# A change to a kernel

A Trainium2 kernel in raw Bass. Each change is traced through the code before it is run; then its result is given, and at the end why.

## The inputs

From the reference program:

~~~python
D_MODEL = 1024
BATCH = 1
SEQ = 512
DEPTH = 1
CHUNK = 64
QBLK = 128
A_QBLK = CHUNK
HEAD_DIM = 64
A_HEADS = 8
A_DIM = A_HEADS * HEAD_DIM
IDX_HEADS = 8
IDX_DIM = 64
TOPK_MAX = 256
B_HEADS = 8
B_DIM = B_HEADS * HEAD_DIM
C_HEADS = 4
C_HEAD_DIM = 128
C_DIM = C_HEADS * C_HEAD_DIM
N_MEM = 256
N_BRANCH = 3
D_FF = ((8 * D_MODEL // 3 + 255) // 256) * 256
REL_BUCKETS = 32
REL_MAX_DIST = 128
EPS = 1e-6
SPLIT_SIZES = (A_DIM, A_DIM, A_DIM, IDX_HEADS * IDX_DIM, IDX_DIM, IDX_HEADS,
               B_DIM, B_DIM, B_DIM, C_DIM, N_BRANCH * D_MODEL)
N_IN = sum(SPLIT_SIZES)
DEPTH_2 = 2
N_A = DEPTH_2 // 2
N_B = DEPTH_2 - N_A
PLE_DIM = 256
ROPE_THETA = 10000.0
A_HEADS_2 = 4
A_DQK = 128
A_DV = 256
A_QK = A_HEADS_2 * A_DQK
A_VW = A_HEADS_2 * A_DV
A_CONV = 4
A_CHUNK = 64
A_COLS = 2 * A_QK + 3 * A_VW + 2 * A_HEADS_2
B_KV_HEADS = 4
B_HD = 128
DILATED_GROUPS = ((128, 1), (512, 4), (2048, 16))
B_GROUPS = len(DILATED_GROUPS)
B_QW = B_GROUPS * B_KV_HEADS * B_HD
def setup_inputs(seed=0):
    out = dict(first_inputs(seed))
    for name, value in second_inputs(seed + 1).items():
        if name != "x":
            out[name + "_2"] = value
    return out
def setup_inputs(seed=0):
    import zlib
    import numpy as np
    out = dict(_drawn_inputs(seed))
    spreads = {}
    factors = {'b_gate': 8.0,
     'g_mem': 8.0,
     'g_mix_post': 3.319,
     'g_ffn_pre': 3.147,
     'g_ffn_post': 4.719,
     'hnorm_a_2': 3.598,
     'norm_kv_2': 8.0,
     'knorm_2': 8.0,
     'norm_b_2': 8.0,
     'qnorm_b_2': 8.0,
     'ple_norm_2': 7.307}
    for name, (base, spread) in spreads.items():
        noise = np.random.default_rng([zlib.crc32(name.encode()), seed]).standard_normal(out[name].shape)
        drawn = base * np.exp(spread * noise) if base else spread * noise
        out[name] = __import__('jax').numpy.asarray(drawn.astype(out[name].dtype))
    for name, factor in factors.items():
        out[name] = (out[name] * factor).astype(out[name].dtype)
    return out
~~~

## The kernel

This version passes the check below. Parts that the changes do not touch are left out, as marked.

~~~python
from contextlib import ExitStack
import math
import numpy as np
import concourse.bass as bass
from concourse import mybir
F32 = mybir.dt.float32
F32R = mybir.dt.float32r
ALU = mybir.AluOpType
ACT = mybir.ActivationFunctionType
AX_X = mybir.AxisListType.X
ds = bass.ds
P = 128
S = 512
# ... lines 14 to 23 left out
BUCKETS = 32
SPAN = 640
# ... lines 26 to 69 left out
    if _name in GROUPS:
        GROUP_NO[_name] = _n
        _n += GROUPS[_name]
V_GAIN = {n: 8 * i for i, n in enumerate(["x", "mem", "ffn", "a2", "kv3", "b3", "g0", "g1"])}
V_BGATE, V_CONV, V_HEAD, V_ROWS = 64, 88, 120, 128
SQ = {n: i for i, n in enumerate(["ident", "ntri", "nones", "bmask", "mmask", "adm"])}
TILE_AT = [0, 512, 1024, 896]
TILE_N = [512, 384, 256, 128]
PACK = 1280
ROW_AT = [0, 128, 384, 768]
def constants():
    p, f = np.arange(P)[:, None], np.arange(P)[None, :]
    sq = np.zeros((P, len(SQ), P), np.float32)
    sq[:, SQ["ident"]] = p == f
    sq[:, SQ["ntri"]] = -1.0 * (p >= f)
    sq[:, SQ["nones"]] = -1.0
    sq[:, SQ["bmask"]] = p < f
    sq[:, SQ["mmask"]] = np.where(p <= f, 0.0, NEG)
    sq[:, SQ["adm"]] = np.where((p < 64) & (f >= 64), FILL, 0.0)
    rel = (np.arange(SPAN) - 511).astype(np.int32)
    n = np.abs(rel)
    ratio = np.log(np.maximum(n, 1).astype(np.float32) / np.float32(8)) / np.float32(math.log(16)) * np.float32(8)
    large = np.minimum(8 + ratio.astype(np.float32).astype(np.int32), 15)
    bucket = np.where(rel > 0, 16, 0) + np.where(n < 8, n, large)
    onehot = (np.arange(BUCKETS)[:, None] == bucket[None, ::-1]).astype(np.float32)
    inv = np.float32(10000.0) ** (-np.arange(0, 128, 2, dtype=np.float32) / np.float32(128))
    ang = np.arange(S, dtype=np.float32)[:, None] * inv[None, :]
    rope = np.stack([np.cos(ang), np.sin(ang)], 1).astype(np.float32)
    q, k = p, np.arange(4 * P)[None, :] - 3 * P
    dil = np.zeros((P, 256 + 512 + 512), np.float32)
    dist = q - k
# ... lines 101 to 111 stand in the diff
LAG_T, LAG_OUT = 3, 4
BESIDE_C = [("iq", 0, 0, 5), ("iq", 1, 5, 8), ("aqk", 0, 13, 7)]
BESIDE_A = [("bqk", s, 8 * s, 8) for s in range(4)]
SCORE_STEPS = [6, 7, 8, 9, 10, 11, 14, 15, 16, 17, 18, 19]
IK_W = 72
def in_step(beside, step):
    return [(stage, s, b, k) for stage, s, first, steps in beside for b in range(2) for k in range(KD)
            if first + (KD * b + k) * steps // (2 * KD) == step]
def slabs_begun(beside, step):
    return [p[:2] for p in in_step(beside, step - 1) if p[2:] == (0, 0)]
def slabs_finished(beside, step):
    return [p[:2] for p in in_step(beside, step - 1) if p[2:] == (1, KD - 1)]
def score_pairs(step):
    return [(j, j // 3, 1 + j % 3) for j, at_step in enumerate(SCORE_STEPS) if at_step == step]
def score_bank(j):
    return 2 if j < 6 else 0
def word_of(u):
    return 4 * (u % 4)
def at(base, i, o, unroll=2):
    return base + o + unroll * i, (base + o) % 2, (base + o) // 2 + unroll // 2 * i
def over_slabs(eng, stage, body, first=0, count=None, unroll=2):
    n = COUNT[stage] - first if count is None else count
    full = n // unroll if n > unroll else 0
    if full:
        with eng.Fori(0, full) as i:
            for s in range(unroll):
                body(i, first + s, first + s + unroll * i)
    for s in range(full * unroll, n):
        body(0, first + s, first + s)
def build(nc, A):
    ctx = ExitStack()
    with ctx:
        _program(nc, A, ctx)
def _program(nc, A, ctx):
    SB0 = 16512
    ARENA = 115
    def place(name, kib, words, dtype=F32, parts=P):
        return nc.alloc_sbuf_tensor_at(name, [parts, words], dtype, offset=SB0 + int(kib * 1024))
    def arena(name, kib, words, dtype=F32, parts=P):
        return place(name, ARENA + kib, words, dtype, parts)
    def sem(name):
        return ctx.enter_context(nc.semaphore(name))
    resid = place("resid", 0, NT * D)
    R3 = resid[:].rearrange("p (t d) -> p t d", t=NT)
    raw = place("raw", 16, 2 * SLAB)
    w_hi = place("w_hi", 32, 2 * SLAB, F32R)
    w_lo = place("w_lo", 48, 2 * SLAB, F32R)
    h_hi = place("h_hi", 64, KD * S, F32R)
    h_lo = place("h_lo", 80, KD * S, F32R)
# ... lines 161 to 167 stand in the diff
    def small(name, words):
        t = place(name, SMALL[0], words)
        SMALL[0] += -(-words * 4 // 32) * 32 / 1024
        assert SMALL[0] <= ARENA
        return t
    NN = len(NORMS)
    sumsq = small("sumsq", NN * NT * 4)
    meansq = small("meansq", NN * NT)
    rstd = small("rstd", NN * NT)
    half_neg = small("half_neg", 16)
    iw = small("iw", NT * 8)
    negmax = small("negmax", 16)
    total = small("total", 16)
    inverse = small("inverse", 16)
    gate_bias = small("gate_bias", 2)
    a_col = small("a_col", 16)
    em_col = small("em_col", 16)
    den = small("den", 16)
    den_inv = small("den_inv", 16)
    head_ss = small("head_ss", 16)
    head_ms = small("head_ms", 16)
    head_rs = small("head_rs", 16)
    top8 = small("top8", 24)
    def const(name):
        return sq[:, SQ[name] * P:(SQ[name] + 1) * P]
    ROW = NT * D
    junk = arena("junk", 88, D)
    xs = arena("xs", 0, ROW)
    xs_mem = arena("xs_mem", 40, 2 * D)
    mem_rows = arena("mem_rows", 32, 2 * D)
# ... lines 198 to 207 left out
    bqkT = arena("bqkT", 16, 8 * S)
    yb_hi, yb_lo = arena("yb_hi", 16, 4 * S, F32R), arena("yb_lo", 24, 4 * S, F32R)
    bv = arena("bv", 64, NT * HALF)
    stick_a = [arena(f"stick_a{n}", k, PACK) for n, k in enumerate((72, 82, 48, 53))]
    sp_raw, sp_hi, sp_lo = arena("sp_raw", 77, PACK), arena("sp_hi", 87, PACK, F32R), arena("sp_lo", 58, PACK, F32R)
    sums_r = place("sums_r", 103.5, 2 * P, F32R)
    aqkT = arena("aqkT", 32, 8 * S)
    ya_hi, ya_lo = arena("ya_hi", 32, 4 * S, F32R), arena("ya_lo", 40, 4 * S, F32R)
    av = arena("av", 58, NT * HALF)
    onehot = arena("onehot", 54, SPAN, parts=BUCKETS)
    rel_sb = arena("rel_sb", 57, 8, parts=BUCKETS)
    bias_row = arena("bias_row", 60, SPAN, parts=8)
    bias = arena("bias", 66, 8 * S)
    offset = [arena(f"offset{a}", 53 + 2 * a, S) for a in range(2)]
    prob = [arena(f"prob{a}", 82 + 2 * a, S) for a in range(4)]
    probT = [place(f"probT{a}", 99.5 + 2 * a, S) for a in range(2)]
    merged_hi, merged_lo = arena("merged_hi", 48, KD * S, F32R), arena("merged_lo", 64, KD * S, F32R)
    gate = [arena(f"gate{a}", 80 + 2 * a, S) for a in range(2)]
    term, summed = arena("term", 84, S), arena("summed", 86, S)
    rows_out = arena("rows_out", 0, ROW)
    f_hi, f_lo = arena("f_hi", 0, NF * S, F32R), arena("f_lo", 44, NF * S, F32R)
    ff_sig, ff_prod = arena("ff_sig", 88, S), arena("ff_prod", 90, S)
    y_hi, y_lo = [ya_hi, yb_hi, yc_hi], [ya_lo, yb_lo, yc_lo]
    qk2T = arena("qk2T", 0, KD * S)
    V1W = 257
    v1 = arena("v1", 16, NT * 4 * V1W)
    o2, z2 = arena("o2", 33, ROW), arena("z2", 49, ROW)
    conv = [arena(f"conv{a}", 65 + 2 * a, S) for a in range(2)]
    convsig = [arena(f"convsig{a}", 69 + 2 * a, S) for a in range(2)]
    decay = [arena("decay0", 65, PACK), place("decay1", 80, PACK)]
# ... lines 238 to 243 stand in the diff
    pT_hi, pT_lo = place("pT_hi", 68, 2 * S, F32R), place("pT_lo", 72, 2 * S, F32R)
    hk_hi, hk_lo = arena("hk_hi", 0, KD * S, F32R), arena("hk_lo", 16, KD * S, F32R)
    xs_b = arena("xs_b", 48, ROW)
    k3, v3 = arena("k3", 40, NT * HALF), arena("v3", 32, NT * HALF)
    k3T, z3T = arena("k3T", 24, 4 * S), arena("z3T", 40, 4 * S)
    q3 = [arena(f"q3{g}", 48 + 8 * g, NT * HALF) for g in range(3)]
    q3T = arena("q3T", 0, 12 * S)
    rope_gc, rope_gs = arena("rope_gc", 72, NT * P), arena("rope_gs", 74, NT * P)
    rope_u = [arena("rope_u0", 76, HALF), arena("rope_u1", 82, HALF)]
    rope_sq = arena("rope_sq", 84, NT * HALF)
    p_rows2 = arena("p_rows2", 78, NT * 256)
    pT2_hi, pT2_lo = arena("pT2_hi", 48, 2 * S, F32R), arena("pT2_lo", 52, 2 * S, F32R)
    prob3 = [arena(f"prob3{a}", 64 + 6 * a, 3 * S) for a in range(4)]
    prob3T = [place(f"prob3T{a}", 80 + 2 * a, S) for a in range(2)]
    prob_y = place("prob_y", 84, S)
    y3_hi, y3_lo = place("y3_hi", 64, 4 * S, F32R), place("y3_lo", 72, 4 * S, F32R)
# ... lines 260 to 269 stand in the diff
    raw_init = sem("raw_init")
    t_done, t_hi, t_lo = sem("transposed"), sem("transposed_hi"), sem("transposed_lo")
    n_sq, n_ms, n_rs, n_xs = sem("norm_sumsq"), sem("norm_meansq"), sem("norm_rstd"), sem("norm_scaled")
    r_tile, r_cols, tile_done = sem("resid_tile_updated"), sem("resid_cols_updated"), sem("whole_tile_done")
    chain_v, chain_a = sem("vector_chain"), sem("scalar_chain")
    col_made, bias_mm, bias_row_made = sem("col_made"), sem("bias_mm"), sem("bias_row_made")
    x_mm, x_relu, x_acc = sem("index_mm"), sem("index_relu"), sem("index_acc")
    at_log, at_neg, at_exp, at_norm = sem("logits"), sem("logits_negated"), sem("exponents"), sem("probs")
    at_tr, at_trc, at_out, at_hi, at_lo = (sem(n) for n in ("probs_T", "probs_T_copied", "attn_out", "attn_hi", "attn_lo"))
    selected = sem("selected")
    sums_made, st_sl = sem("sums_constants"), sem("stick_sp_lo")
    at_y = sem("attn_bank_read")
    mask_made, offset_made = sem("masks_made"), sem("offset_made")
    st_z, st_ln, st_sp, st_r, st_a, st_am, st_pv, st_hi, st_lo = (sem(n) for n in (
        "stick_z", "stick_ln", "stick_sp", "stick_r", "stick_a", "stick_masked", "stick_pv", "stick_hi", "stick_lo"))
    cv, cv_sig = sem("conv_done"), sem("conv_sig")
    merge_step, ffn_step = sem("merge_step"), sem("ffn_step")
    lo_merged, lo_ffn, cv_mul = sem("merged_lo_made"), sem("ffn_lo_made"), sem("conv_first_silu")
    iw_T, iw_made = sem("index_weights_T"), sem("index_weights")
    m_abs, m_rows, m_colT, m_cols = (sem(n) for n in ("gate_rows_ln", "gate_rows", "gate_cols_T", "gate_cols"))
    m_s, m_e, m_em, m_w, m_out, m_h, m_ss, m_ms, m_rs, m_y = (sem(n) for n in (
        "mlstm_s", "mlstm_decay", "mlstm_masked", "mlstm_w", "mlstm_out", "mlstm_h", "mlstm_ss", "mlstm_ms", "mlstm_rs", "mlstm_y"))
    v1_ones = sem("v1_ones")
    rp_pow = sem("rope_k_pow")
    rp_sq, rp_ms, rp_rs, rp_done, rp_T, rp_Tc = (sem(n) for n in (
        "rope_squares", "rope_ms", "rope_rs", "rope_done", "rope_T", "rope_T_copied"))
    w_sum = sem("window_sums")
    iq_lo = sem("first_index_query_lo")
    seam_lo, rows_made = sem("seam_slab_lo_piece"), sem("projected_rows_gained")
    first_lo = sem("first_slabs_lo")
    out_done = sem("out_done")
# ... lines 301 to 310 left out
    def diagonals(buf):
        return [buf[:, 0:1024].rearrange("p (t c) -> p t c", t=2)[:, :, 0:P],
                buf[:, TILE_AT[3]:TILE_AT[3] + 2 * P].rearrange("p (t c) -> p t c", t=2)]
# ... lines 314 to 319 left out
    def _(sp):
        for t in range(2):
            sp.dma_start(mem_rows[:, t * D:(t + 1) * D], A["mem"][t * P:(t + 1) * P, :]).then_inc(ld_mem[t], 16)
        sp.dma_start(sq[:], A["c_sq"]).then_inc(ld_const, 16)
# ... lines 324 to 409 left out
    def _(pool):
# ... lines 411 to 515 left out
        for h in range(4):
            pool.wait_ge(m_e, h + 1)
            keep_causal(decay[h % 2], m_em, False)
# ... lines 519 to 557 left out
    def _(pe):
        def mm(out, lhsT, rhs, start, stop, **kw):
            return pe.matmul(out, lhsT, rhs, start=start, stop=stop, **kw)
        def mm3(out, l_hi, l_lo, r_hi, r_lo, start, stop):
            mm(out, l_hi, r_hi, start, False)
            mm(out, l_hi, r_lo, False, False)
            return mm(out, l_lo, r_hi, False, stop)
# ... lines 565 to 617 left out
        def gemm_T(stage, x_hi, x_lo, kt=KD, tok=S, first=0, count=None, after=None, whole=True):
# ... lines 619 to 630 left out
        def gemm_wide(stage, c, x_hi, x_lo, half, kt=KD, ready=None, bank_free=None, between=None, after_tile=None):
# ... lines 632 to 654 left out
        def gemm_rows(stage, x_hi, x_lo, kt=KD, tok=S, width=256, first=0, count=None, after=None, between=None, whole=True):
# ... lines 656 to 676 left out
        mm(banks[0:8, 2, 0:512], rel_sb[:], onehot[:, 0:512], True, True)
        mm(banks[0:8, 3, 0:SPAN - 512], rel_sb[:], onehot[:, 512:SPAN], True, True).then_inc(bias_mm, 1)
# ... lines 679 to 725 left out
        for step in range(16 + LAG_OUT):
            if step < 16:
                h, t = divmod(step, 4)
                attn_logits(U_C + step, lambda u: mm(banks[:, 4 + u % 2, 0:N_MEM], cqT[:, h * S + t * P:h * S + (t + 1) * P],
# ... lines 730 to 733 left out
            if step >= LAG_OUT:
# ... lines 735 to 741 left out
                for m in range(2):
                    ins = mm(banks[:, 7, t * P:(t + 1) * P], mv[:, m * HALF + h * P:m * HALF + (h + 1) * P],
# ... lines 744 to 750 left out
            for j, pair, t in score_pairs(step):
# ... lines 752 to 755 left out
                for b in range(2):
                    rows = slice(64 * b, 64 * b + 64)
                    mm(banks[:, score_bank(j) + b, 0:(t + 1) * P], iqT[rows, pair * S + t * P:pair * S + (t + 1) * P],
# ... lines 759 to 767 left out
        def pair_logits(n):
            pe.wait_ge(at_neg, U_A + n)
            for m in (n, n + 1):
# ... lines 771 to 773 left out
                mm(banks[:, 4 + m % 2, 0:w], aqkT[rows, (h // 2) * S + t * P:(h // 2) * S + (t + 1) * P],
                   aqkT[rows, (4 + h // 2) * S:(4 + h // 2) * S + w], True, True).then_inc(at_log, 1)
        def pair_outputs(n):
# ... lines 777 to 780 left out
            for kt in range(t + 1):
                for b in range(2):
                    h = 2 * pair + b
                    ins = mm(banks[64 * b:64 * b + 64, 7, t * P:(t + 1) * P], av[:, kt * HALF + h * 64:kt * HALF + (h + 1) * 64],
# ... lines 785 to 805 left out
        def stick_tiles(h):
            return [flat[:, stick_at(h) + TILE_AT[kt]:stick_at(h) + TILE_AT[kt] + TILE_N[kt]] for kt in range(NT)]
        def stick_z_mm(h, tiles):
            rows = slice(64 * (h % 2), 64 * (h % 2) + 64)
            for kt in tiles:
                ins = mm(stick_tiles(h)[kt], bqkT[rows, (4 + h // 2) * S + kt * P:(4 + h // 2) * S + (kt + 1) * P],
                         bqkT[rows, (h // 2) * S + kt * P:(h // 2 + 1) * S], kt != 3, False, skip_group_check=True)
            ins.then_inc(st_z, 1)
        def stick_sums(h, part, pairs):
            for jt, kt in pairs:
                off = (kt - jt) * P
                ins = mm(stick_tiles(h)[jt][:, off:], sums_r[:, 0:P] if jt == kt else sums_r[:, P:2 * P],
                         part[:, TILE_AT[kt]:TILE_AT[kt] + TILE_N[kt]], False, part is sp_lo and kt == NT - 1, skip_group_check=True)
            return ins
        def stick_pair(p):
# ... lines 821 to 823 left out
            for kt in range(NT):
                for b in range(2):
                    h = 2 * p + b
                    ins = mm(banks[64 * b:64 * b + 64, p % 2, kt * P:], bv[:, kt * HALF + h * 64:kt * HALF + (h + 1) * 64],
                             stick_a[h % 4][:, TILE_AT[kt]:TILE_AT[kt] + TILE_N[kt]], kt == 0, kt == NT - 1, skip_group_check=True)
# ... lines 829 to 938 left out
                              k == 0, k == KD - 1)
            ins.then_inc(slab_used, 1)
        slots = [(BASE["ffn_in"] + s) % 2 for s in range(2)]
        in_turn = [(0, 0), (1, 0), (0, 4), (1, 4)]
        by_halves("ffn", [(2 * slots[s], 2, ffn_weights(slots[s]), pieces_in("ffn_in", s, 3 * s + 1, in_turn)) for s in range(2)])
        body_ffn(0, 2, 2, pieces_in("ffn_in", 2, 7, [(0, 0), (0, 4), (1, 0), (1, 4)]))
        over_slabs(pe, "ffn_in", body_ffn, 3, NF - 3)
        gemm_whole("ffn_out", f_hi, f_lo, lambda k: pe.wait_ge(lo_ffn, k + 1))
        def gate_row_weights(w, b, k):
            return slot_of(w, BASE["gt2"] % 2)[:, k * P:(k + 1) * P]
        def qk_weights(w, b, k):
            return slot_of(w, BASE["qk2"] % 2)[:, k * 256 + b * P:k * 256 + (b + 1) * P]
        by_halves("a2", [(2 * (BASE["gt2"] % 2), 1, gate_row_weights, pieces_in("gt2", 0, 10, [(0, 0), (0, 4)])),
                         (2 * (BASE["qk2"] % 2), 2, qk_weights, pieces_in("qk2", 0, 11, [(0, 0), (0, 2), (0, 4), (0, 6)]))])
        qk_pieces = pieces_in("qk2", 1, 14, [(0, 0), (0, 2), (0, 4), (0, 6)])
        gemm_T("qk2", h_hi, h_lo, first=1, count=3, after=lambda k: qk_pieces(0, k), whole=False)
        gemm_wide("v2", 0, h_hi, h_lo, 1)
        wait_emptied(EV_A["v2"], EV_V["v2"])
        gemm_wide("v2", 1, h_hi, h_lo, 0)
        for c in range(2):
            wait_emptied(EV_A["v2"] + 2 * (c + 1), EV_V["v2"] + 2 * (c + 1))
            gemm_wide("o2", c, h_hi, h_lo, 1 - c)
        for c in range(2):
            pe.wait_ge(ev_a, EV_A["o2"] + 4 * (c + 1))
            gemm_wide("z2", c, h_hi, h_lo, 1 - c)
        pe.wait_ge(m_rows, 2)
        pe.wait_ge(ev_v, EV_V["z2"] + 4)
        for n, row in enumerate((a_row, em_row)):
            for t in range(NT):
                ins = pe.transpose(banks[:, 6, 16 * n + 4 * t:16 * n + 4 * t + 4], row[:, t * P:(t + 1) * P], const("ident")[0:4, 0:4])
# ... lines 969 to 981 stand in the diff
                    ins = mm(flat[:, TILE_AT[kt]:TILE_AT[kt] + TILE_N[kt]], qk2T[:, (4 + h) * S + kt * P:(4 + h) * S + (kt + 1) * P],
                             qk2T[:, h * S + kt * P:(h + 1) * S], kt != 3, kt in (0, 2, 3), skip_group_check=True)
                ins.then_inc(m_s, 1)
            if step >= 1:
                h = step - 1
                if step == 1:
                    pe.wait_ge(m_cols, 2)
                if step == 4:
                    pe.wait_ge(m_w, 4)
                    transposes("y2", rows_of(o2), 2)
                for t in range(NT):
                    if h:
                        pe.wait_ge(m_h, 4 * (h - 1) + t + 1)
                    for kt in range(t + 1):
                        off = TILE_AT[kt] + (t - kt) * P
                        ins = mm(banks[:, 4 + t, 0:V1W], wts[h % 2][:, off:off + P], v1[:, (4 * kt + h) * V1W:(4 * kt + h + 1) * V1W], kt == 0, kt == t)
                    ins.then_inc(m_out, 1)
                    if (step, t) == (4, 2):
                        transposes("y2", rows_of(o2), 2, first=2)
        def rest_of_y2():
            pe.wait_ge(m_h, 16)
            pe.wait_ge(ld_p, 16)
            transposes("p0", lambda t: p_rows[:, t * 256:(t + 1) * 256], 2)
            transposes("y2b", rows_of(o2), 4, first=4)
        gemm_wide("wout2", 0, y2_hi, y2_lo, 0, ready=lambda k: pe.wait_ge(t_lo, TR["y2" if k < 4 else "y2b"] + k + 1), between=rest_of_y2)
        gemm_wide("wout2", 1, y2_hi, y2_lo, 1)
        def gated_addition(g_name, gate_stage, plain_stage, p_hi, p_lo, between=None):
            gemm_whole(plain_stage, p_hi, p_lo)
            for k in range(4):
                bank = transposed_bank(g_name, k)
# ... lines 1012 to 1073 left out
        def d_logits(u):
            h, t = divmod(u - U_D, 4)
            n = (t + 1) * P
            for w in range(3):
                k0 = max(0, n - 256) if w == 0 else 0
                c0 = 256 if (w, t) == (0, 3) else 0
                ins = mm(banks[:, 3 * (u % 2) + w, c0:c0 + n - k0], q3T[:, (4 * w + h) * S + t * P:(4 * w + h) * S + (t + 1) * P],
                         k3T[:, h * S + k0:h * S + n], True, True)
            return ins
        for step in range(16 + LAG_OUT):
# ... lines 1084 to 1090 left out
            if step >= LAG_OUT:
# ... lines 1092 to 1096 left out
                for kt in range(t + 1):
                    ins = mm(banks[:, 7, t * P:(t + 1) * P], v3[:, kt * HALF + h * P:kt * HALF + (h + 1) * P],
# ... lines 1099 to 1115 left out
    def _(act):
# ... lines 1117 to 1122 left out
        act.dma_start(onehot[:], A["c_onehot"]).then_inc(ld_onehot, 16)
# ... lines 1124 to 1203 left out
        def exponents(u, buf, n):
            act.wait_ge(at_neg, u + 1)
            act.activation(buf[:, 0:n], buf[:, 0:n], ACT.Exp, bias=negmax[:, word_of(u):word_of(u) + 1], scale=-1.0,
                           accum_out=total[:, word_of(u):word_of(u) + 1]).then_inc(at_exp, 1)
        def copy_probs(u, dst, n, tr=None):
            act.wait_ge(at_tr, u + 1)
            if u >= 2:
                act.wait_ge(at_out, u - 1)
            act.activation(dst[:, 0:n], banks[:, 6, 0:n], ACT.Copy).then_inc(at_trc, 1)
        U_C, U_A, U_D = 0, 16, 48
        for t in range(2):
            act.wait_ge(ld_mem[t], 16)
            squares("mem", t, mem_rows[:, t * D:(t + 1) * D])
        act.wait_ge(slab_in[0], 32)
        act.activation(slot_of(w_hi, 0), slot_of(raw, 0), ACT.Copy).then_inc(hi_made, 1)
        act.wait_ge(col_made, 2)
        transposed_hi("mem", KD, V_GAIN["mem"], memT_hi, N_MEM)
        split_hi(0, "mk", 0)
        act.wait_ge(bias_row_made, 1)
        act.dma_start(scratch.ap(), bias_row[:]).then_inc(bias_out, 16)
        for t in range(NT):
            act.wait_ge(ld_x[t // 2], 16)
            squares("x", t, R3[:, t])
        each_slab("mk", to_T(mkT, N_MEM), split_first=False)
        split_hi(0, "mv", 0)
        act.wait_ge(slab_used, BASE["mv"] + 1)
        to_rows(mv, HALF, 2)(0, 0, 0, BASE["mv"] % 2)
        transposed_hi("x", 4, V_GAIN["x"], h_hi)
        split_hi(0, "mv", 1)
        transposed_hi("x", KD, V_GAIN["x"], h_hi, first=4)
        act.wait_ge(slab_used, BASE["mv"] + 2)
        to_rows(mv, HALF, 2)(0, 1, 1, (BASE["mv"] + 1) % 2)
# ... lines 1236 to 1242 stand in the diff
        def beside(slabs, step, empty):
            for stage, s in slabs_finished(slabs, step):
                act.wait_ge(slab_used, BASE[stage] + s + 1)
                empty[stage, s](0, s, s, (BASE[stage] + s) % 2)
            for stage, s in slabs_begun(slabs, step):
                split_hi(0, stage, s)
        def index_keys(i, s, j, slot):
            act.activation(ikT[0:64, :], banks[0:64, 2 * slot, :], ACT.Copy)
            act.activation(ikT[64:128, :], banks[0:64, 2 * slot, :], ACT.Copy).then_inc(ev_a, 1)
        def index_relus(step):
            for j, pair, t in score_pairs(step):
                act.wait_ge(x_mm, 2 * j + 2)
                if j >= 2:
                    act.wait_ge(x_acc, 2 * j - 2)
                for b in range(2):
                    at_ = 2 * (j % 2) + b
                    act.activation(relu[:, at_ * S:at_ * S + (t + 1) * P], banks[:, score_bank(j) + b, 0:(t + 1) * P], ACT.Relu,
                                   scale=0.125).then_inc(x_relu, 1)
        each_slab("ik", index_keys)
        empty_c = {("iq", 0): to_T(iqT), ("iq", 1): to_T(iqT), ("aqk", 0): to_T(aqkT, scale=0.125)}
        for step in range(16 + LAG_OUT):
            index_relus(step - 1)
            if 0 <= step - LAG_T < 16:
                u = U_C + step - LAG_T
                copy_probs(u, probT[u % 2], N_MEM)
            if step < 16:
                exponents(U_C + step, prob[(U_C + step) % 4], N_MEM)
            if (step - LAG_OUT) % 4 == 3 and step >= LAG_OUT:
                h = (step - LAG_OUT) // 4
                act.wait_ge(at_out, U_C + 4 * h + 4)
# ... lines 1273 to 1301 left out
        for step in range(8 + 2):
            if step < 8:
# ... lines 1304 to 1311 left out
                for n, c in enumerate((LATER, FIRST)):
                    act.wait_ge(chain_a, made[n])
                    made[n] = chained(act.activation(e[:, c], e[:, c], ACT.Exp, scale=-1.0))
# ... lines 1315 to 1317 left out
            if 1 <= step <= 8:
                h = step - 1
                for n, c in enumerate((LATER, FIRST)):
                    act.wait_ge(st_r, 2 * h + n + 1)
                    act.activation(stick_a[h % 4][:, c], flat[:, stick_at(h) + c.start:stick_at(h) + c.stop], ACT.Exp).then_inc(st_a, 1)
# ... lines 1323 to 1333 left out
        act.dma_start(dil[:], A["c_dil"]).then_inc(ld_late, 16)
# ... lines 1335 to 1379 left out
        act.dma_start(gain_row[:], A["g_ffn_post"].partition_broadcast(P)).then_inc(ld_gain, 16)
# ... lines 1381 to 1385 left out
            act.wait_ge(slab_used, BASE["ffn_in"] + s + 1)
            ffn_gate(0, s, s, (BASE["ffn_in"] + s) % 2)
            if s == 0:
                split_hi(0, "ffn_in", 1)
        each_slab("ffn_in", ffn_gate, 2, NF - 2)
        each_slab("ffn_out", None, 0, COUNT["ffn_out"] - 1)
        projection_squares("ffn_out", "fpost", "a2", "a2", lambda: split_hi(0, "ffn_out", COUNT["ffn_out"] - 1), lambda: split_hi(0, "gt2", 0))
        act.wait_ge(ev_v, EV_V["gt2"])
        act.dma_start(gain_row[:, 0:P], A["knorm_2"].partition_broadcast(P)).then_inc(ld_gain, 16)
        act.dma_start(gain_row[:, P:2 * P], A["qnorm_b_2"].partition_broadcast(P)).then_inc(ld_gain, 16)
        def conv_sigmoid(i, s, j, slot):
            act.wait_ge(cv, 2 * j + 1)
            act.activation(convsig[0][:], conv[0][:], ACT.Sigmoid).then_inc(cv_sig, 1)
            act.wait_ge(cv, 2 * j + 2)
            act.activation(convsig[1][:], conv[1][:], ACT.Sigmoid).then_inc(ev_a, 1)
        act.wait_ge(slab_used, BASE["qk2"])
        split_hi(0, "qk2", 0)
        act.wait_ge(m_rows, 1)
        link(act.activation(nf_row[:], f_row[:], ACT.Abs))
        link(act.activation(nf_row[:], nf_row[:], ACT.Exp, scale=-1.0))
        act.activation(nf_row[:], nf_row[:], ACT.Ln, bias=1.0).then_inc(m_abs, 1)
        for s in range(COUNT["qk2"]):
            if s + 1 < COUNT["qk2"]:
                split_hi(0, "qk2", s + 1)
            else:
                split_hi(0, "v2", 0)
            conv_sigmoid(0, s, s, (BASE["qk2"] + s) % 2)
        rows_v = v1[:].rearrange("p (t h c) -> p t h c", t=NT, h=4)
        for c in range(2):
            split_group("v2", c, c > 0)
            for t in (0, 2):
# ... lines 1417 to 1425 stand in the diff
        act.wait_ge(slab_used, BASE["wout2"])
        load_p(0)
        act.wait_ge(m_cols, 1)
        act.activation(em_col[:], em_col[:], ACT.Exp).then_inc(m_cols, 1)
# ... lines 1430 to 1440 stand in the diff
                    split_hi(0, "wout2", 0)
            if step >= 2:
                h = step - 2
                if h:
                    act.wait_ge(m_ss, h)
                for t in range(NT):
                    act.wait_ge(m_h, 4 * h + t + 1)
                    ins = act.activation(junk[:, 256 * t:256 * t + 256], o2[:, t * D + h * 256:t * D + (h + 1) * 256], ACT.Square,
                                         accum_out=head_ss[:, 4 * h + t:4 * h + t + 1])
                    if (step, t) == (5, 2):
                        transposed_hi("y2", 4, V_HEAD, y2_hi, first=2)
                ins.then_inc(m_ss, 1)
            if step == 4:
                transposed_hi("y2", 2, V_HEAD, y2_hi)
        act.wait_ge(m_ss, 4)
        transposed_hi("p0", 2, None, pT_hi)
        transposed_hi("y2b", KD, V_HEAD, y2_hi, first=4)
        def gated_addition(out_stage, g_name, gate_stage, plain_stage, cols_before, next_norm):
            for c in range(2):
                split_group(out_stage, c, False)
                for t in range(NT):
                    act.wait_ge(ev_v, EV_V[out_stage] + 4 * c + t + 1)
                    square_columns(g_name, c, t)
            split_hi(0, plain_stage, 0)
            for t in range(NT):
                wait_tile(act, plain_stage, t)
                act.activation(ple_proj[:, t * D:t * D + 512], banks[:, 2 * t, :], ACT.Copy).then_inc(ev_a, 1)
            split_hi(0, gate_stage, 0)
            transposed_hi(g_name, KD, V_GAIN[g_name], h_hi)
            for c in range(2):
# ... lines 1471 to 1543 left out
        for step in range(16 + LAG_OUT):
# ... lines 1545 to 1547 left out
            if step < 16:
# ... lines 1549 to 1555 left out
                act.activation(packed, packed, ACT.Exp, bias=negmax[:, least:least + 1], scale=-1.0,
# ... lines 1557 to 1559 left out
    def _(dve):
# ... lines 1561 to 1739 left out
        dve.tensor_copy(sums_r[:], sq[:, SQ["ntri"] * P:(SQ["ntri"] + 2) * P]).then_inc(sums_made, 1)
        for step in range(8 + 2):
            for n, c in enumerate((LATER, FIRST)) if step < 8 else ():
# ... lines 1743 to 1748 left out
                if n == 0:
                    d = sp_raw[:, TILE_AT[1]:TILE_AT[1] + P]
                    dve.tensor_tensor(d, d, const("bmask"), ALU.mult)
                    d = sp_raw[:, TILE_AT[3]:TILE_AT[3] + 2 * P].rearrange("p (t c) -> p t c", t=2)
# ... lines 1753 to 1855 left out
        dve.tensor_scalar(f_row[:], f_row[:], gate_bias[0:4, 1:2], None, ALU.add).then_inc(m_rows, 1)
# ... lines 1857 to 1869 left out
            for b in range(2):
                f = 2 * s + b
                if b == 0:
                    dve.wait_ge(cv_sig, s + 1)
                else:
                    dve.wait_ge(ev_a, EV_A["qk2"] + s + 1)
                dve.scalar_tensor_tensor(out=qk2T[:, f * S:(f + 1) * S], in0=conv[b][:], scalar=1.0 if f < 4 else 128.0 ** -0.5,
                                         in1=convsig[b][:], op0=ALU.mult, op1=ALU.mult).then_inc(ev_v if b else cv_mul, 1)
            dve.wait_ge(cv_mul, s + 1)
            dve.wait_ge(ev_v, EV_V["qk2"] + s + 1)
        dve.wait_ge(m_abs, 1)
        link(dve.tensor_scalar(f_row[:], f_row[:], -1.0, 0.0, ALU.mult, ALU.max))
        link(dve.tensor_tensor(nf_row[:], f_row[:], nf_row[:], ALU.add))
        link(dve.tensor_tensor_scan(f_row[:], nf_row[:], nf_row[:], 0.0, ALU.add, ALU.max))
        link(dve.tensor_tensor(a_row[:], i_row[:], f_row[:], ALU.add))
        link(dve.tensor_tensor_scan(m_row[:], a_row[:], a_row[:], 0.0, ALU.max, ALU.max))
        dve.tensor_tensor(em_row[:], f_row[:], m_row[:], ALU.subtract).then_inc(m_rows, 1)
        rows_v = v1[:].rearrange("p (t h c) -> p t h c", t=NT, h=4)
        for c in range(2):
            for t in (1, 3):
                wait_tile(dve, "v2", t, c)
                dve.tensor_copy(rows_v[:, t, 2 * c:2 * c + 2, 0:256], banks[:, 4 * (1 - c) + t, :].rearrange("p (h c) -> p h c", h=2)).then_inc(ev_v, 1)
        for c in range(2):
            for t in range(NT):
                dve.wait_ge(ev_a, EV_A["z2"] + 4 * c + t + 1)
                part = z2[:, t * D + 512 * c:t * D + 512 * c + 512]
                dve.tensor_tensor(part, banks[:, 4 * (1 - c) + t, :], part, ALU.mult).then_inc(ev_v, 1)
        dve.wait_ge(m_colT, 1)
        dve.tensor_copy(em_col[:], banks[:, 6, 16:32])
        dve.tensor_copy(a_col[:], banks[:, 6, 0:16]).then_inc(m_cols, 1)
        for step in range(4 + 2):
# ... lines 1901 to 1907 stand in the diff
            if step >= 2:
                h = step - 2
                dve.wait_ge(m_ss, h + 1)
                c = slice(4 * h, 4 * h + 4)
                dve.tensor_scalar(head_ms[:, c], head_ss[:, c], 1.0 / 256, EPS, ALU.mult, ALU.add).then_inc(m_ms, 1)
            if step == 4:
                transposed_lo("y2", 2, V_HEAD, y2_hi, y2_lo)
            if 1 <= step <= 4:
                h = step - 1
                for t in range(NT):
                    i4 = slice(4 * t + h, 4 * t + h + 1)
                    y = o2[:, t * D + h * 256:t * D + (h + 1) * 256]
                    dve.wait_ge(m_out, 4 * h + t + 1)
                    link(dve.tensor_scalar(den[:, i4], banks[:, 4 + t, 256:257], -1.0, em_col[:, i4], ALU.mult, ALU.max))
                    link(dve.tensor_tensor(den[:, i4], banks[:, 4 + t, 256:257], den[:, i4], ALU.max))
                    link(dve.reciprocal(den_inv[:, i4], den[:, i4]))
                    dve.scalar_tensor_tensor(out=y, in0=banks[:, 4 + t, 0:256], scalar=den_inv[:, i4], in1=y, op0=ALU.mult,
                                             op1=ALU.mult).then_inc(m_h, 1)
                    if (step, t) == (4, 2):
                        transposed_lo("y2", 4, V_HEAD, y2_hi, y2_lo, first=2)
            if step >= 2:
                h = step - 2
                dve.wait_ge(m_rs, h + 1)
                for t in range(NT):
                    c = slice(t * D + h * 256, t * D + (h + 1) * 256)
                    ins = dve.scalar_tensor_tensor(out=o2[:, c], in0=o2[:, c], scalar=head_rs[:, 4 * h + t:4 * h + t + 1], in1=z2[:, c],
                                                   op0=ALU.mult, op1=ALU.mult)
                ins.then_inc(m_y, 1)
        transposed_lo("p0", 2, None, pT_hi, pT_lo)
        transposed_lo("y2b", KD, V_HEAD, y2_hi, y2_lo, first=4)
        def gated_addition(out_stage, g_name, gate_stage, plain_stage):
# ... lines 1939 to 1960 left out
        kv_root = mean_squares("kv3")
        transposed_lo("kv3", KD, V_GAIN["kv3"], hk_hi, hk_lo, first=4)
        scaled_rows("kv3", kv_root, resid, xs_b)
        def rope_tables(gain):
            cos_sin = rope[:].rearrange("p (t s c) -> p t s c", t=NT, s=2)
            gains = gain_row[:, gain:gain + P].rearrange("p (s c) -> p s c", s=2)
            gc, gs = (b[:].rearrange("p (t s c) -> p t s c", t=NT, s=2) for b in (rope_gc, rope_gs))
            for half in range(2):
                cos, sin = cos_sin[:, :, 0, :], cos_sin[:, :, 1, :]
                own, other = (gains[:, s, :].unsqueeze(1).broadcast_to([P, NT, 64]) for s in (half, 1 - half))
                dve.tensor_tensor(gc[:, :, half, :], cos, own, ALU.mult)
                ins = dve.scalar_tensor_tensor(out=gs[:, :, half, :], in0=sin, scalar=1.0 if half else -1.0, in1=other,
                                               op0=ALU.mult, op1=ALU.mult)
            link(ins)
        def rope_rows(group):
            dst = k3 if group == 0 else q3[group - 1]
            half = 0 if group == 0 else (group + 1) % 2
            for t in range(NT):
                bank, turned = banks[:, 4 * half + t, :], rope_u[t % 2]
                x = bank.rearrange("p (h c) -> p h c", h=4)
                u = turned[:].rearrange("p (h c) -> p h c", h=4)
                gc = rope_gc[:, t * P:(t + 1) * P].unsqueeze(1).broadcast_to([P, 4, P])
                gs = [rope_gs[:, t * P + 64 * k:t * P + 64 * k + 64].unsqueeze(1).broadcast_to([P, 4, 64]) for k in range(2)]
                dve.wait_ge(rp_sq, 4 * group + t + 1)
                dve.tensor_tensor(u[:, :, 0:64], x[:, :, 64:128], gs[0], ALU.mult)
                link(dve.tensor_tensor(u[:, :, 64:128], x[:, :, 0:64], gs[1], ALU.mult))
                link(dve.tensor_tensor(x, x, gc, ALU.mult))
                dve.tensor_tensor(dst[:, t * HALF:(t + 1) * HALF], bank, turned[:], ALU.add).then_inc(ev_v, 1)
                ins = dve.tensor_reduce(head_ss[:, 4 * t:4 * t + 4], rope_sq[:, t * HALF:(t + 1) * HALF].rearrange("p (h c) -> p h c", h=4),
                                        AX_X, ALU.add)
# ... lines 1991 to 1997 stand in the diff
        rope_tables(P)
        transposed_lo("b3", KD, V_GAIN["b3"], h_hi, h_lo)
        for t in (1, 3):
            wait_tile(dve, "kv3", t, 1)
            dve.tensor_scalar(v3[:, t * HALF:(t + 1) * HALF], banks[:, 4 + t, :], root_of("kv3", t), None, ALU.mult).then_inc(ev_v, 1)
        rope_rows(1)
        rope_rows(2)
        transposed_lo("p1", 2, None, pT2_hi, pT2_lo)
        rope_rows(3)
        for s in range(COUNT["z3"]):
            dve.wait_ge(ev_a, EV_A["z3"] + s + 1)
            part = z3T[:, 2 * s * S:2 * (s + 1) * S]
            dve.tensor_tensor(part, flat[:, 2048 + 1024 * s:3072 + 1024 * s], part, ALU.mult).then_inc(ev_v, 1)
        dve.wait_ge(rp_Tc, 16)
        for step in range(16 + LAG_OUT):
            if step < 16:
                u, t = U_D + step, step % 4
                n = (t + 1) * P
                n0 = min(n, 256)
                b = word_of(u)
                dve.wait_ge(at_log, u + 1)
                dve.wait_ge(at_tr, u - 3)
                buf, b0 = prob3[u % 4], 3 * (u % 2)
                if t == 3:
                    parts = [(buf[:, 256:256 + 1280], flat[:, b0 * 512 + 256:b0 * 512 + 1536], dil[:])]
                elif t == 2:
                    parts = [(buf[:, S - 256:S], banks[:, b0, 0:256], dil[:, 0:256]),
                             (buf[:, S:S + 2 * n].rearrange("p (w c) -> p w c", w=2), banks[:, b0 + 1:b0 + 3, 0:n],
                              dil[:, 256:].rearrange("p (w c) -> p w c", w=2)[:, :, S - n:S])]
                else:
                    parts = [(buf[:, S - n:S + 2 * n].rearrange("p (w c) -> p w c", w=3), banks[:, b0:b0 + 3, 0:n],
                              dil[:].rearrange("p (w c) -> p w c", w=5)[:, 0:5:2, 256 - n:256])]
# ... lines 2030 to 2061 left out
def kernel(**inputs):
# ... lines 2063 to 2069 left out
    for name in _INS:
        a = _np.asarray(inputs[name])
        a = a.reshape(a.shape[1:]) if name in _FLAT else a
        if name == "p_2":
            a = a.reshape(a.shape[0], a.shape[2], a.shape[3])
        laid_out[name] = _np.ascontiguousarray(a)
    laid_out.update(constants())
    for name, a in laid_out.items():
        arrays[f"in_{name}"] = a
        aps[name] = nc.dram_tensor(f"in_{name}", a.shape, _mybir.dt.from_np(a.dtype), kind="ExternalInput").ap()
    out = nc.dram_tensor("out", (1, S, D), _mybir.dt.float32, kind="ExternalOutput").ap()
# ... lines 2081 to 2084 left out
~~~

## The check

Each version is built for the chip and then run in the instruction-level simulator with its race detector on. The run must end, and the outputs must be finite and agree with the reference within bounds. A version can fail by a data race, a semaphore race, a deadlock, NaN or inf, wrong values, a read of memory that it has not written, or a refusal by the build. The simulator fills memory that was never written with NaN and refuses most reads of bytes that still belong to an earlier tile.

## Change 1, to the kernel above

~~~diff
--- before.py
+++ after.py
@@ -101,11 +101,7 @@
     dil[:, 0:256] = np.where((dist >= 0) & (dist <= 128), 0.0, NEG)[:, 256:]
     for i, r in ((0, 4), (1, 16)):
         dil[:, 256 + 512 * i:768 + 512 * i] = np.where((dist >= 0) & (dist % r == 0), 0.0, NEG)
-    pick = np.zeros((4, 4, P), np.float32)
-    for h in range(4):
-        pick[h, h] = 1.0
-    return {"c_sq": sq.reshape(P, -1), "c_onehot": onehot, "c_rope": rope, "c_dil": dil,
-            "c_pick": pick.reshape(4, -1)}
+    return {"c_sq": sq.reshape(P, -1), "c_onehot": onehot, "c_rope": rope, "c_dil": dil}
 def head_and_tile(n):
     return 2 * (n // 8) + n % 2, n % 8 // 2
 N_VEC = 12
@@ -161,7 +157,6 @@
     sq = place("sq", 96, len(SQ) * P)
     dil = place("dil", 99.5, 1280)
     rope = place("rope", 104.5, NT * 128)
-    pick = place("pick", 106.5, 4 * P)
     gain_row = place("gain_row", 108.5, D)
     col = place("col", 112.5, V_ROWS)
     SMALL = [113.0]
@@ -238,6 +233,7 @@
     wts = [arena("wts0", 70, PACK), place("wts1", 85, PACK)]
     rows4 = [arena(n, 75 + 2 * i, S, parts=4) for i, n in enumerate(["i_row", "f_row", "nf_row", "a_row", "m_row", "em_row"])]
     i_row, f_row, nf_row, a_row, m_row, em_row = rows4
+    m_all = [arena(f"m_all{h}", (75, 77, 79, 87)[h], S) for h in range(4)]
     y2_hi, y2_lo = arena("y2_hi", 0, KD * S, F32R), arena("y2_lo", 65, KD * S, F32R)
     ple_proj, ple_gate = arena("ple_proj", 33, ROW), arena("ple_gate", 49, ROW)
     p_rows = place("p_rows", 64, NT * 256)
@@ -260,10 +256,12 @@
     banks = ctx.enter_context(nc.psum_tensor("banks", [P, 8, 512], F32))
     flat = banks[:].rearrange("p b n -> p (b n)")
     scratch = nc.dram_tensor("bias_scratch", (8, SPAN), F32, kind="Internal")
+    row_scratch = nc.dram_tensor("row_scratch", (4, S), F32, kind="Internal")
     ld_vec, ld_const = sem("ld_vec"), sem("ld_const")
     ld_x, ld_mem = [sem("ld_x0"), sem("ld_x1")], [sem("ld_mem0"), sem("ld_mem1")]
     ld_onehot, bias_out, ld_bias, ld_gain, ld_p = (sem(n) for n in ("ld_onehot", "bias_out", "ld_bias", "ld_gain", "ld_p"))
     ld_gates, ld_late = sem("ld_gates"), sem("ld_late")
+    row_out, row_in = sem("stabiliser_row_out"), sem("stabiliser_rows_in")
     slab_in = [sem("slab_in0"), sem("slab_in1")]
     hi_made, lo_made, slab_used = sem("hi_made"), sem("lo_made"), sem("slab_used")
     ev_a, ev_v = sem("emptied_by_scalar"), sem("emptied_by_vector")
@@ -969,13 +967,9 @@
         ins.then_inc(m_colT, 1)
         pe.wait_ge(ev_a, EV_A["wout2"])
         pe.wait_ge(ev_v, EV_V["wout2"])
-        pe.wait_ge(ld_late, 48)
         for step in range(4 + 1):
             if step < 4:
                 h = step
-                if h:
-                    pe.wait_ge(m_e, h)
-                mm(banks[:, 3, :], pick[0:4, h * P:(h + 1) * P], m_row[:], True, True).then_inc(m_s, 1)
                 if h:
                     pe.wait_ge(m_w, h)
                 for kt in range(NT):
@@ -1236,7 +1230,6 @@
         split_hi(0, "cq", 0)
         each_slab("cq", to_T(cqT), split_first=False)
         act.dma_start(rope[:].rearrange("p (t c) -> p t c", t=NT), A["c_rope"].rearrange("(t p) b c -> p t (b c)", p=P)).then_inc(ld_late, 16)
-        act.dma_start(pick[0:4, :], A["c_pick"]).then_inc(ld_late, 16)
         act.dma_start(gain_row[:], A["g_mix_post"].partition_broadcast(P)).then_inc(ld_gain, 16)
         for b in range(2):
             act.dma_start(gate_bias[0:4, b:b + 1], A["b_gate_a_2"][4 * b:4 * b + 4].rearrange("(h o) -> h o", o=1)).then_inc(ld_gates, 16)
@@ -1417,9 +1410,14 @@
                 wait_tile(act, "v2", t, c)
                 act.activation(rows_v[:, t, 2 * c:2 * c + 2, 0:256], banks[:, 4 * (1 - c) + t, :].rearrange("p (h c) -> p h c", h=2),
                                ACT.Copy).then_inc(ev_a, 1)
+        act.wait_ge(m_rows, 2)
+        act.dma_start(row_scratch.ap(), m_row[:]).then_inc(row_out, 16)
         for c in range(2):
             split_group("o2", c)
             sigmoid_group("o2", c, 1 - c, o2)
+        act.wait_ge(row_out, 16)
+        for h in range(4):
+            act.dma_start(m_all[h][:], row_scratch.ap()[h].partition_broadcast(P)).then_inc(row_in, 16)
         for c in range(2):
             split_group("z2", c)
             sigmoid_group("z2", c, 1 - c, z2)
@@ -1430,11 +1428,12 @@
         for step in range(4 + 2):
             if step < 4:
                 h = step
-                act.wait_ge(m_s, 2 * h + 1)
+                if h == 0:
+                    act.wait_ge(row_in, 64)
                 if h >= 2:
                     act.wait_ge(m_w, h - 1)
                 for kt in range(NT):
-                    ins = act.activation(decay[h % 2][:, TILE_AT[kt]:TILE_AT[kt] + TILE_N[kt]], banks[:, 3, kt * P:], ACT.Exp,
+                    ins = act.activation(decay[h % 2][:, TILE_AT[kt]:TILE_AT[kt] + TILE_N[kt]], m_all[h][:, kt * P:], ACT.Exp,
                                          bias=a_col[:, 4 * kt + h:4 * kt + h + 1], scale=-1.0)
                 ins.then_inc(m_e, 1)
                 if step == 0:
@@ -1901,7 +1900,7 @@
             if step < 4:
                 h = step
                 dve.wait_ge(m_em, h + 1)
-                dve.wait_ge(m_s, 2 * h + 2)
+                dve.wait_ge(m_s, h + 1)
                 if h >= 2:
                     dve.wait_ge(m_out, 4 * (h - 1))
                 dve.tensor_tensor(wts[h % 2][:], flat[:, 0:PACK], decay[h % 2][:], ALU.mult).then_inc(m_w, 1)
@@ -1991,7 +1990,7 @@
             link(ins)
             dve.tensor_scalar(head_ms[:, 0:16], head_ss[:, 0:16], 1.0 / P, EPS, ALU.mult, ALU.add).then_inc(rp_ms, 1)
         dve.wait_ge(ld_gain, 64)
-        dve.wait_ge(ld_late, 48)
+        dve.wait_ge(ld_late, 32)
         rope_tables(0)
         rope_rows(0)
         dve.wait_ge(ev_v, EV_V["kv3"] + 4)
~~~

### Trace

1. Hunks in order.
 - `constants`: drops `pick` and the `c_pick` input.
 - Placement: drops the `pick` buffer at 106.5 KiB.
 - `m_all`: four new [128, 512] fp32 buffers at arena 75, 77, 79 and 87.
 - New DRAM tensor `row_scratch` (4, S); new semaphores `row_out`, `row_in`.
 - PE: drops `ld_late` 48, the `m_e` wait, the matmul into bank 3 and its `m_s` increment.
 - ACT: drops the `c_pick` load.
 - ACT: `m_row` goes to DRAM after `m_rows` 2, then four broadcast loads come back.
 - ACT decay: reads `m_all[h]` instead of bank 3, behind `row_in` 64.
 - DVE: `m_s` 2h+2 becomes h+1; `ld_late` 48 becomes 32.

2. `ld_late` counts. The printed increments are `dil` (16), `rope` (16) and, before, `pick` (16). Without `pick` the total is 32, and `dve.wait_ge(ld_late, 32)` asks for all of it. The removed PE wait served only the `pick` read. Closed.

3. `m_s` counts. PE now increments once per head, on the last tile's matmul, so after head h it is h+1: 1 at h=0, 2 at h=1, 4 at h=3. DVE waits `m_s, h + 1`. The ACT wait on `m_s` is gone. Matching.

4. Does PE still need `m_e`? That wait kept bank 3 until ACT had read it. The score tiles sit in `flat[:, 0:1280]`, banks 0 to 2, and neither the score matmuls nor the decay use bank 3 now. PE rewrites banks 0 to 2 for head h after `m_w` h, which DVE raises when the product has read them. Closed.

5. Can the new ACT wait `m_rows` 2 deadlock? DVE raises the second `m_rows` on `em_row`, after `m_abs`, which ACT issued before `qk2`. That DVE chain precedes its v2 copies and needs nothing from ACT after the new wait. No cycle.

6. DRAM round trip. `m_row` is written by the second scan, whose `link` precedes the `em_row` instruction that increments `m_rows`. ACT waits 2, then starts the store. `act.wait_ge(row_out, 16)` precedes the four loads; the Trainium skill's DMA page says the full 16 means all data landed. Four loads raise `row_in` to 64 and the decay waits for 64, the whole sum. The partial-count hazard does not arise. Each destination is 128 partitions of 512 words, and the DRAM source broadcast is a permitted repeat.

7. Who else uses the `m_all` bytes? `m_all[0]` takes arena 75 to 77, `i_row`; `m_all[1]` takes 77 to 79, `f_row`; `m_all[2]` takes 79 to 81, `nf_row`. The last readers are `a_row` (i and f), the first scan (nf) and `em_row` (f), all finished by `m_rows` 2. `a_row`, `m_row` and `em_row` at 81 to 87 stay untouched, so the later PE transposes of `a_row` and `em_row` are safe. Closed.

8. `y2_lo` is arena 65 to 81 and also covers `m_all[0..2]`. Its pieces 0 to 3 use 65 to 73; pieces 4 to 7, 73 to 81, come from `transposed_lo("y2b", ...)` after the loop. By then DVE has finished all four heads, each behind the decay through `m_em`. Closed. `wts0` ends at 75.

9. `m_all[3]`: arena 87, 512 words of 4 bytes, 2 KiB, so 87 to 89. `junk = arena("junk", 88, D)` with D = 1024 covers 88 to 92. The two share 88 to 89: words 256..511 of `m_all[3]` are words 0..255 of `junk`. Is `junk` written while `m_all[3]` is live?

10. The ACT loop has six steps.
 - Step 0: decay of head 0. Step 1: head 1.
 - Step 2: decay of head 2 from `m_all[2]`; then `if step >= 2` with h=0 runs Square into `junk[:, 256 * t:256 * t + 256]`. At t=0 that is junk words 0..255, exactly the shared KiB.
 - Step 3: decay of head 3, kt=0 reads `m_all[3][:, 0:512]`, kt=1 reads 128.., kt=2 reads 256.., kt=3 reads 384... All four reads meet overwritten words.
 The loads completed before step 0 and nothing reloads the row. The columns of query tiles 2 and 3 of head 3 are lost on every schedule.

11. Is that write ordered with the step 3 read? The Square at t=0 carries no increment; `ins.then_inc(m_ss, 1)` belongs to t=3. Before the step 3 decay the printed ACT wait is `act.wait_ge(m_w, h - 1)`, value 2. DVE raises `m_w` to 2 in its step 1, before it waits for any `m_ss`, so this says nothing of the Square. ACT's own `act.wait_ge(m_ss, h)` in step 3 stands after the decay. Reaching t=3 needs only `m_h` 4, from DVE's head 0, not completion of the earlier Square.

12. Does ACT queue order cover it? The Trainium skill calls the ScalarE queue strict FIFO, which is issue order; its VectorE page reports a ScalarE accumulator output read stale by the next operation without a semaphore, and treats same-engine read-after-write as needing one. The kernel itself chains such pairs: `link(act.activation(nf_row...))`, and `if h: act.wait_ge(m_ss, h)` before `junk` is written again. So the pair Square to `junk` then Exp from `m_all[3]` is a write and read of the same SBUF bytes with no completion edge.

13. What values would follow if the write simply lands first? The exponent becomes a minus a square of `o2` instead of a minus the running maximum. The running maximum is what keeps it non-positive on causal entries; without it the exponent can be wrong by much and can overflow, since a includes a growing cumulative sum. On a chip, wrong values or inf would follow, later than the unordered access.

14. Remaining places. `m_cols` and `a_col` waits are untouched. `pick` has no printed reader left. ACT may read SBUF for the decay input; it is fp32 and in bounds. No other fault appears in the printed lines.

15. Weighing. The overlap of `m_all[3]` with `junk` is certain. It is met first as an unordered write and read of the same bytes on ACT at steps 2 and 3, which the race detector should report. If same-engine order were accepted, the outcome on a chip would be wrong values, or inf through the lost stabiliser. The forecast is a data race.

Verdict before the run: it fails with a data race (chance of passing: 4 in 100).

### Result

The version failed with a data race.

~~~text
RaceCondition: Single-core race (core 0)
READ(m_all3_155) without proper synchronization with prior op WRITE(junk_77) which is Activation instruction #514, but this READ is only synchronized with Activation instructions through #509.
Prior Instruction I-9308 : ACT Activation wait:S[mlstm_h]>=1 out=[dt.float32@junk_77_set:[[1024, 128], [1, 256]], dt.float32@head_ss_73_set:[[16, 128], [1, 1]]] in=[dt.float32@o2_136_set:[[4096, 128], [1, 256]], 0, 1, 0] func=ActivationFunctionType.Square 
Current Instruction I-9316 : ACT Activation wait:S[mlstm_w]>=2 out=[dt.float32@decay1_143_set:[[1280, 128], [1, 512]]] in=[dt.float32@m_all3_155_set:[[512, 128], [1, 512]], dt.float32@a_col_69_set+3:[[16, 128], [1, 1]], -1, 0] func=ActivationFunctionType.Exp 
~~~

## Trying a fix

Steps 9 to 12 found it: prior write I-9308 is the head 0 Square at t=0 into `junk` words 0 to 255; current read I-9316 is the head 3 Exp from `m_all[3]` into `decay1`. ACT is synchronized only through #509, not #514. The row needs 2 KiB of its own; `pick` freed 106.5 to 108.5.

~~~diff
--- before.py
+++ after.py
@@ -234,5 +234,5 @@
     rows4 = [arena(n, 75 + 2 * i, S, parts=4) for i, n in enumerate(["i_row", "f_row", "nf_row", "a_row", "m_row", "em_row"])]
     i_row, f_row, nf_row, a_row, m_row, em_row = rows4
-    m_all = [arena(f"m_all{h}", (75, 77, 79, 87)[h], S) for h in range(4)]
+    m_all = [arena(f"m_all{h}", 75 + 2 * h, S) for h in range(3)] + [place("m_all3", 106.5, S)]
     y2_hi, y2_lo = arena("y2_hi", 0, KD * S, F32R), arena("y2_lo", 65, KD * S, F32R)
     ple_proj, ple_gate = arena("ple_proj", 33, ROW), arena("ple_gate", 49, ROW)
~~~

The last row now fills 106.5 to 108.5 KiB, between `rope` and `gain_row`, so no Square touches it. `pick` was live there until the same loop, which makes a left-out overlapping buffer unlikely. The other three rows keep their places, and the counts of `row_in`, `m_s` and `ld_late` are unchanged. The remaining risk is a later fault hidden by this race, for instance around `y2_lo` after the loop. A pass is likely. Chance of passing: 92 in 100.

The patched version passed the check.

The run confirms that the row at 106.5 shares no bytes that the check sees in conflict, and no later fault showed there; the patched version was not run on a chip. It cures the fault, adds no wait and keeps the whole change, giving up only the 2 KiB that dropping `pick` had freed. The forecast for this fix rested in part on left-out lines, since a buffer placed there could overlap 106.5 to 108.5; the pass supports it only as far as the simulator goes.

## Why change 1 failed

An ACT write and a later ACT read of the same SBUF bytes need a completion edge; the Trainium skill's VectorE page asks for a semaphore in a same-engine read-after-write. Here an edge alone would still leave squares in the row, since the loads are not repeated. Before the change the row was broadcast into PSUM bank 3 for each head, out of reach of `junk`. A chip would likely be harmed too (not run): by the code, head 3's decay would read squares.

The trace in hindsight. The forecast was right. Steps 9 to 11 decided it and hold. In step 10, "on every schedule" goes further than steps 11 and 12 and the message, which leave the write and the read unordered. The recounts hold: `row_in` 64, `m_s` h+1, `y2_lo` pieces 4 to 7 at 73 to 81. The result settles the doubt in step 12: the checker does not accept ACT's queue order between the two activations. The patched version keeps `m_all[0..2]` at 75, 77 and 79 and passed, which supports steps 7 and 8 as far as the simulator goes. Step 13's wrong values or inf were not seen; the check stopped at the race. Step 2 counted only printed increments of `ld_late`; the pass supports its total of 32.

To carry over. When a value is kept in a hand-placed SBUF buffer, add up its byte range and compare it with every buffer that may be written between its load and its last read, including throwaway outputs such as `junk`.
